# A change to a kernel

A Trainium2 kernel in raw Bass. Each change is traced through the code before it is run; then its result is given, and at the end why.

## The inputs

From the reference program:

~~~python
D_MODEL = 1024
BATCH = 1
SEQ = 512
DEPTH = 1
D_MIX = D_MODEL
D_ATTN = D_MIX // 2
N_ATTN_HEADS = 8
HEAD_DIM = D_ATTN // N_ATTN_HEADS
D_CONV = D_MIX - D_ATTN
CONV_WIDTH = 31
Q_BLOCK = 128
D_IN_PROJ = 3 * D_ATTN + N_ATTN_HEADS + 2 * D_CONV
N_KEYS = 128
N_EXPERTS = N_KEYS * N_KEYS
PEER_HEADS = 8
PEER_QUERY_DIM = 256
PEER_HALF = PEER_QUERY_DIM // 2
PEER_TOPK = 16
PEER_CHUNK = 128
D_PLE = 256
EPS = 1e-6
LN_EPS = 1e-5
kernel_name = "hymba_fox_conformer_peer_layer"
_drawn_inputs = setup_inputs
def setup_inputs(seed: int = 0) -> dict:
    key = jax.random.key(seed)
    ks = jax.random.split(key, 24)
    f32 = jnp.float32
    nrm = lambda k, shape, sc: jax.random.normal(k, shape, f32) * sc
    gain = lambda k, shape: 1.0 + 0.05 * jax.random.normal(k, shape, f32)
    L = DEPTH
    return {
        "x": nrm(ks[0], (BATCH, SEQ, D_MODEL), 1.0),
        "p": nrm(ks[1], (DEPTH, BATCH, SEQ, D_PLE), 1.0),
        "ln_mix": gain(ks[2], (L, D_MODEL)),
        "w_in": nrm(ks[3], (L, D_MODEL, D_IN_PROJ), D_MODEL ** -0.5),
        "b_fgate": 2.0 + 0.5 * jax.random.normal(ks[4], (L, N_ATTN_HEADS), f32),
        "q_norm": gain(ks[5], (L, HEAD_DIM)),
        "k_norm": gain(ks[6], (L, HEAD_DIM)),
        "conv_w": nrm(ks[7], (L, CONV_WIDTH, 1, D_CONV), CONV_WIDTH ** -0.5),
        "conv_b": nrm(ks[8], (L, D_CONV), 0.02),
        "conv_ln_g": gain(ks[9], (L, D_CONV)),
        "conv_ln_b": nrm(ks[10], (L, D_CONV), 0.02),
        "attn_out_norm": gain(ks[11], (L, D_ATTN)),
        "conv_out_norm": gain(ks[12], (L, D_CONV)),
        "w_out": nrm(ks[13], (L, D_MIX, D_MODEL), D_MIX ** -0.5),
        "ln_ffn": gain(ks[14], (L, D_MODEL)),
        "w_peer_q": nrm(ks[15], (L, D_MODEL, PEER_HEADS * PEER_QUERY_DIM), D_MODEL ** -0.5),
        "sub_keys1": nrm(ks[16], (L, N_KEYS, PEER_HALF), PEER_HALF ** -0.5),
        "sub_keys2": nrm(ks[17], (L, N_KEYS, PEER_HALF), PEER_HALF ** -0.5),
        "expert_u": nrm(ks[18], (L, N_EXPERTS, D_MODEL), D_MODEL ** -0.5),
        "expert_v": nrm(ks[19], (L, N_EXPERTS, D_MODEL), PEER_HEADS ** -0.5),
        "ln_pl": gain(ks[20], (L, D_MODEL)),
        "w_pl_gate": nrm(ks[21], (L, D_MODEL, D_MODEL), D_MODEL ** -0.5),
        "w_pl_proj": nrm(ks[22], (L, D_PLE, D_MODEL), D_PLE ** -0.5),
    }
def setup_inputs(seed=0):
    import zlib
    import numpy as np
    out = dict(_drawn_inputs(seed))
    spreads = {}
    factors = {'conv_ln_b': 3.472, 'ln_pl': 8.0}
    for name, (base, spread) in spreads.items():
        noise = np.random.default_rng([zlib.crc32(name.encode()), seed]).standard_normal(out[name].shape)
        drawn = base * np.exp(spread * noise) if base else spread * noise
        out[name] = __import__('jax').numpy.asarray(drawn.astype(out[name].dtype))
    for name, factor in factors.items():
        out[name] = (out[name] * factor).astype(out[name].dtype)
    return out
~~~

## The kernel

This version passes the check below. Parts that the changes do not touch are left out, as marked.

~~~python
from contextlib import ExitStack
import concourse.bass as bass
from concourse import mybir
from concourse.alu_op_type import AluOpType as ALU
F32, F32R, BF16, U32 = mybir.dt.float32, mybir.dt.float32r, mybir.dt.bfloat16, mybir.dt.uint32
ACT = mybir.ActivationFunctionType
AX = mybir.AxisListType
P = 128
D = 1024
S = 512
TT = S // P
KC = D // P
DA = 512
CC = DA // P
H = 8
DH = DA // H
CW = 31
PH = 8
TOP = 16
NK = 128
PLE = 256
EPS, LN_EPS = 1e-6, 1e-5
NEG = -1e38
PROJ = 0
GLU = PROJ + PLE // P
FG = GLU + 2 * CC
QK = FG + 1
VV = QK + 2 * CC
WO = VV + CC
PQ = WO + KC
EU = PQ + 2 * PH
EV = EU + NK
GA = EV + NK
END = GA + KC
RING = 4
LEAD = 3
STEP = 16
CLEAD = 2
CHUNK = 32
GT = 4
GW = GT * CHUNK
UT = 4
UNITS = P // UT
UCHUNK = CHUNK // UT
URING = 4
C_LNMIX, C_LNFFN, C_LNPL, C_YG = 0, KC, 2 * KC, 3 * KC
C_QN = 4 * KC
C_KN = C_QN + 1
C_BF = C_KN + 1
C_CB = C_BF + 1
C_CW = C_CB + CC
C_END = C_CW + CC * CW
N_CONSTS = 26
def slot(s):
    return s % RING
def hybrid_layer(nc, x, pT, stream, cols, rows, keysT, out, act_dram, gate_dram):
    ctx = ExitStack()
    with ctx:
        def sb(name, shape, dt=F32):
            return ctx.enter_context(nc.sbuf_tensor(name, shape, dt))
        def sem(name):
            return ctx.enter_context(nc.semaphore(name))
        xs = sb("xs", [P, TT, D])
# ... lines 64 to 67 left out
        ahi = sb("ahi", [P, KC, S], F32R)
        alo = sb("alo", [P, KC, S], F32R)
        colc = sb("colc", [P, C_END])
        ident = sb("ident", [P, P])
        iota = sb("iota", [P, P])
        epsc = sb("epsc", [P, 2])
        qgain = sb("qgain", [P, 1])
        ss = sb("ss", [P, 4, TT, 2])
        ms = sb("ms", [P, 4, TT, 2])
        sd = sb("sd", [P, 4, TT, 2])
        rs = sb("rs", [P, 4, TT, 2])
        diag = sb("diag", [P, TT, 2, P])
        xf = sb("xf", [P, 2, S])
        junk = sb("junk", [P, D])
        ps = ctx.enter_context(nc.psum_tensor("ps", [P, 8, S], F32))
        front = ctx.enter_context(ExitStack())
        def fb(name, shape, dt=F32):
            return front.enter_context(nc.sbuf_tensor(name, shape, dt))
# ... lines 86 to 105 left out
        with ExitStack() as only_projection:
            def ob(name, shape, dt=F32):
                return only_projection.enter_context(nc.sbuf_tensor(name, shape, dt))
# ... lines 109 to 112 left out
        with ExitStack() as before_attention:
            def ob(name, shape, dt=F32):
                return before_attention.enter_context(nc.sbuf_tensor(name, shape, dt))
# ... lines 116 to 129 left out
        def eb(name, shape, dt=F32):
            return peer.enter_context(nc.sbuf_tensor(name, shape, dt))
# ... lines 132 to 138 left out
        def rb(name, shape, dt=F32):
            return route.enter_context(nc.sbuf_tensor(name, shape, dt))
# ... lines 141 to 158 left out
        def rb(name, shape, dt=F32):
            return gates.enter_context(nc.sbuf_tensor(name, shape, dt))
# ... lines 161 to 183 left out
        qgain_done = sem("qgain_done")
        hi_done, lo_done = sem("hi_done"), sem("lo_done")
        mm_done = sem("mm_done")
        p_hi_done, p_lo_done = sem("p_hi_done"), sem("p_lo_done")
        pp_act, pp_dve = sem("pp_act"), sem("pp_dve")
        NORMS = ("x", "y", "h1", "h2")
        sq_done = {n: sem("sq_" + n) for n in NORMS}
        ms_done = {n: sem("ms_" + n) for n in NORMS}
        sd_done = {n: sem("sd_" + n) for n in NORMS}
        rs_done = {n: sem("rs_" + n) for n in NORMS}
        diag_done = {n: sem("diag_" + n) for n in NORMS}
        tr_done = {n: sem("tr_" + n) for n in NORMS}
        xf_done = {n: sem("xf_" + n) for n in NORMS}
        nhi_done = {n: sem("nhi_" + n) for n in NORMS}
        nlo_done = {n: sem("nlo_" + n) for n in NORMS}
        sig_done, glu_done, conv_done = sem("sig_done"), sem("glu_done"), sem("conv_done")
# ... lines 200 to 204 left out
        logits, max_done, exp_done, pT_tr, pT_done, o_done, rden_done, att_done = (
            sem(n) for n in ("logits", "max_done", "exp_done", "pT_tr", "pT_done", "o_done", "rden_done",
                             "att_done"))
# ... lines 208 to 210 left out
        h1_done, h2_done = sem("h1_done"), sem("h2_done")
# ... lines 212 to 225 left out
        def wait(e, sm, value, g=None, per=STEP):
            e.wait_ge(sm, value if g is None else g * per + value)
        def turn(n, g, per=STEP):
            return n if g is None else g * per + n
        def split_hi(act, s, g=None):
            if s >= END:
                return
            wait(act, w_in[slot(s)], 16 * (s // RING + 1), g, 16 * STEP // RING)
            if s >= RING:
                wait(act, mm_done, s - RING + 1, g)
            act.activation(whi[:, slot(s)], raw[:, slot(s)], ACT.Copy).then_inc(hi_done, 1)
        def split_lo(dve, s, g=None):
            if s >= END:
                return
            wait(dve, hi_done, s + 1, g)
            dve.tensor_tensor(wlo[:, slot(s)], raw[:, slot(s)], whi[:, slot(s)], ALU.subtract).then_inc(lo_done, 1)
        def u_tile(pe, s, bank, g=None):
            wait(pe, lo_done, s + 1, g)
            wh = whi[:, slot(s)].rearrange("p (k c) -> p k c", k=KC)
            wl = wlo[:, slot(s)].rearrange("p (k c) -> p k c", k=KC)
            for k in range(KC):
                pe.matmul(ps[:, bank], wl[:, k], ahi[:, k], start=(k == 0), stop=False)
                pe.matmul(ps[:, bank], wh[:, k], alo[:, k], start=False, stop=False)
                last = pe.matmul(ps[:, bank], wh[:, k], ahi[:, k], start=False, stop=(k == KC - 1))
            last.then_inc(mm_done, 1)
        def v_tile(pe, s, a_hi, a_lo, first, final, g=None):
            wait(pe, lo_done, s + 1, g)
            for t in ((1, 2, 3, 0) if s == EV and first else range(TT)):
                if s == EV and first and t == 0:
                    pe.wait_ge(u_free, 2 * PH + NK)
                tok = slice(t * P, (t + 1) * P)
                for n, (a, w) in enumerate(((a_lo, whi), (a_hi, wlo), (a_hi, whi))):
                    for half in range(2):
                        last = pe.matmul(ps[:, 2 * t + half], a[:, tok], w[:, slot(s), half * S:(half + 1) * S],
                                         start=(first and n == 0), stop=(final and n == 2))
            last.then_inc(mm_done, 1)
        def norm_src(name, t, g):
            if name == "y":
                return (att, yc)[g][:, t]
            return xs[:, t]
        def groups(name):
            return 2 if name == "y" else 1
        def width(name):
            return D // groups(name)
        def norm_act_squares(act, name, t):
            n = NORMS.index(name)
            for g in range(groups(name)):
                act.activation(junk[:, g * width(name):(g + 1) * width(name)], norm_src(name, t, g), ACT.Square,
                               accum_out=ss[:, n, t, g:g + 1]).then_inc(sq_done[name], 1)
        def norm_act_root(act, name, t):
            n, G = NORMS.index(name), groups(name)
            act.wait_ge(ms_done[name], t + 1)
            act.activation(sd[:, n, t, :G], ms[:, n, t, :G], ACT.Sqrt).then_inc(sd_done[name], 1)
        def norm_dve_mean(dve, name, t):
            n, G = NORMS.index(name), groups(name)
            dve.wait_ge(sq_done[name], G * (t + 1))
            dve.tensor_scalar(ms[:, n, t, :G], ss[:, n, t, :G], 1.0 / width(name), EPS, ALU.mult,
                              ALU.add).then_inc(ms_done[name], 1)
        def norm_dve_diag(dve, name, t):
            n, G = NORMS.index(name), groups(name)
            dve.wait_ge(sd_done[name], t + 1)
            dve.reciprocal(rs[:, n, t, :G], sd[:, n, t, :G]).then_inc(rs_done[name], 1)
            dve.wait_ge(rs_done[name], t + 1)
            for g in range(G):
                dve.tensor_scalar(diag[:, t, g], ident[:], rs[:, n, t, g:g + 1], None,
                                  ALU.mult).then_inc(diag_done[name], 1)
        def norm_pe(pe, name, t):
            G = groups(name)
            for b in range(2):
                g = b if G == 2 else 0
                pe.wait_ge(diag_done[name], G * t + g + 1)
                for c in range(4):
                    col = c if G == 2 else 4 * b + c
                    last = pe.matmul(ps[:, 2 * t + b, c * P:(c + 1) * P],
                                     norm_src(name, t, g)[:, col * P:(col + 1) * P], diag[:, t, g],
                                     start=True, stop=True)
                last.then_inc(tr_done[name], 1)
        GAIN = {"x": C_LNMIX, "y": C_YG, "h1": C_LNFFN, "h2": C_LNPL}
        def norm_dst(buf, t, b):
            return buf[:, 4 * b:4 * b + 4, t * P:(t + 1) * P]
        def norm_dve_gain(dve, name, n):
            t, b = n // 2, n % 2
            dve.wait_ge(tr_done[name], n + 1)
            if n >= 2:
                dve.wait_ge(nlo_done[name], n - 1)
            g0 = GAIN[name] + 4 * b
            dve.tensor_tensor(xf[:, n % 2].rearrange("p (c t) -> p c t", c=4),
                              ps[:, n].rearrange("p (c t) -> p c t", c=4),
                              colc[:, g0:g0 + 4].unsqueeze(2).broadcast_to([P, 4, P]),
                              ALU.mult).then_inc(xf_done[name], 1)
        def norm_act_hi(act, name, n):
            act.wait_ge(xf_done[name], n + 1)
            act.activation(norm_dst(ahi, n // 2, n % 2), xf[:, n % 2].rearrange("p (c t) -> p c t", c=4),
                           ACT.Copy).then_inc(nhi_done[name], 1)
        def norm_dve_lo(dve, name, n):
            dve.wait_ge(nhi_done[name], n + 1)
            dve.tensor_tensor(norm_dst(alo, n // 2, n % 2), xf[:, n % 2].rearrange("p (c t) -> p c t", c=4),
                              norm_dst(ahi, n // 2, n % 2), ALU.subtract).then_inc(nlo_done[name], 1)
        def norm_dve_split(dve, name):
            for n in range(2 * TT + 1):
                if n < 2 * TT:
                    norm_dve_gain(dve, name, n)
                if n >= 1:
                    norm_dve_lo(dve, name, n - 1)
        LN_AT = 20
        HEADS = [(q, h) for q in range(TT) for h in range(H)]
        def units(j):
            return [(j - 4) * 4 + i for i in range(4)] if 4 <= j < 4 + UNITS // 4 else []
        block = ctx.enter_context(nc.Block())
        @block.sync
        def _(sp):
            def load(s, g=None):
                if s >= END:
                    return
                if s >= RING:
                    wait(sp, lo_done, s - RING + 1, g)
                sp.dma_start(raw[:, slot(s)], stream[turn(s, g)]).then_inc(w_in[slot(s)], 16)
            sp.dma_start(p_raw[:], pT).then_inc(p_in, 16)
            load(0)
            load(1)
            for t in range(TT):
                sp.dma_start(xs[:, t], x[t * P:(t + 1) * P, :]).then_inc(x_in[t], 16)
            sp.dma_start(colc[:], cols).then_inc(col_in, 16)
            sp.dma_start(lnrows[:], rows).then_inc(row_in, 16)
            for s in range(2, EU):
                load(s)
                if s == WO + 3:
                    sp.wait_ge(nlo_done["y"], 2 * TT)
                    sp.dma_start(kT[:], keysT).then_inc(key_in, 16)
            with sp.Fori(0, NK // STEP) as g:
                for j in range(STEP):
                    load(EU + j, g)
            def load_group(n, g=None):
                b = n % 2
                if g is None:
                    h_src, g_src = act_dram[GT * n:GT * n + GT], gate_dram[:, :, n * GW:(n + 1) * GW]
                else:
                    h_src = act_dram[bass.ds(g * STEP + GT * n, GT)]
                    g_src = gate_dram[:, :, bass.ds(g * (STEP * CHUNK) + n * GW, GW)]
                sp.dma_start(hq[:, b], h_src.rearrange("a p t -> p a t")).then_inc(hq_in[b], 16)
                sp.dma_start(gq[:, b], g_src.rearrange("c p n -> p c n")).then_inc(gq_in[b], 16)
            for s in range(EV, EV + RING - 1):
                load(s)
# ... lines 369 to 399 left out
            def step(ins):
                ins.then_inc(consts, 1)
                n[0] += 1
                if n[0] < N_CONSTS:
                    pool.wait_ge(consts, n[0])
# ... lines 405 to 436 left out
        def _(act):
            def v_copy(n):
                act.wait_ge(v_tr, n + 1)
                act.activation(vt[:, :, n * P:(n + 1) * P], ps[:, 4 + n % 2].rearrange("p (t c) -> p t c", t=TT),
                               ACT.Copy).then_inc(vt_done, 1)
            act.wait_ge(p_in, 16)
            act.activation(p_hi[:], p_raw[:], ACT.Copy).then_inc(p_hi_done, 1)
            for s in range(2):
                split_hi(act, s)
            for t in range(TT):
                act.wait_ge(x_in[t], 16)
                if t >= 1:
                    act.wait_ge(sq_done["x"], t)
                norm_act_squares(act, "x", t)
            for t in range(TT):
                norm_act_root(act, "x", t)
            for s in range(2, RING):
                split_hi(act, s)
            act.wait_ge(mm_done, PROJ + 2)
            for b in range(4):
                act.activation(pp[:, b // 2, (b % 2) * S:(b % 2 + 1) * S], ps[:, b], ACT.Copy).then_inc(pp_act, 1)
            for s in range(RING, GLU + LEAD):
                split_hi(act, s)
            act.wait_ge(col_in, 16)
            for n in range(2 * TT):
                norm_act_hi(act, "x", n)
            act.wait_ge(consts, N_CONSTS)
            for s in range(GLU, WO):
                split_hi(act, s + LEAD)
                if s < FG:
                    if (s - GLU) % 2 == 0:
                        c = (s - GLU) // 2
                        act.wait_ge(mm_done, s + 1)
                        if c >= 2:
                            act.wait_ge(glu_done, c - 1)
                        act.activation(sig[:, c % 2], ps[:, 0], ACT.Sigmoid).then_inc(sig_done, 1)
                elif s == FG:
                    act.wait_ge(mm_done, s + 1)
                    act.activation(fz[:, 0], ps[0:H, 0], ACT.Identity,
                                   bias=colc[0:H, C_BF:C_BF + 1]).then_inc(f_act, 1)
                    act.wait_ge(f_act, 1)
                    act.activation(fz[:, 1], fz[:, 0], ACT.Abs).then_inc(f_act, 1)
# ... lines 479 to 502 left out
            for i in range(len(HEADS) + 1):
# ... lines 504 to 512 left out
                if i < len(HEADS):
# ... lines 514 to 518 left out
                    act.activation(pr[:, i % 3, :n], ps[:, 2 + i % 2, :n], ACT.Exp, bias=nmax[:, i:i + 1],
                                   accum_out=den[:, i:i + 1]).then_inc(exp_done, 1)
                if i >= 1:
                    q, h = HEADS[i - 1]
# ... lines 523 to 525 left out
                        act.wait_ge(o_done, i - 2)
                    act.activation(pT_sb[:, (i - 1) % 2, :n], ps[:, 4 + (i - 1) % 2, :n],
                                   ACT.Copy).then_inc(pT_done, 1)
            for t in range(TT):
                act.wait_ge(att_done, 2 * t + 2)
                act.wait_ge(yc_done, t + 1)
                if t >= 1:
                    act.wait_ge(sq_done["y"], 2 * t)
                norm_act_squares(act, "y", t)
            for t in range(TT):
                norm_act_root(act, "y", t)
            act.wait_ge(mm_done, WO)
            for n in range(2 * TT):
                norm_act_hi(act, "y", n)
            for s in range(WO, WO + KC):
                split_hi(act, s + LEAD)
            for t in range(TT):
                act.wait_ge(h1_done, t + 1)
                if t >= 1:
                    act.wait_ge(sq_done["h1"], t)
                norm_act_squares(act, "h1", t)
            for t in range(TT):
                norm_act_root(act, "h1", t)
            for n in range(2 * TT):
                norm_act_hi(act, "h1", n)
            for s in range(PQ, EU + 1):
                n = s - PQ
                if s < EU:
                    split_hi(act, s + LEAD)
                    act.wait_ge(mm_done, s + 1)
                    if n >= 2:
                        act.wait_ge(sc_mm, n - 1)
                    act.activation(qp[:, n % 2], ps[:, s % 2], ACT.Copy).then_inc(u_free, 1)
                if n >= 1:
                    act.wait_ge(sc_mm, n)
                    act.activation(sc[:, :, (n - 1) * NK:n * NK],
                                   ps[:, 2 + (n - 1) % 2].rearrange("p (t k) -> p t k", t=TT),
                                   ACT.Copy).then_inc(sc_done, 1)
            def gelu(n, g=None):
                wait(act, mm_done, EU + n + 1, g)
                if n >= RING:
                    wait(act, h_stored[n % RING], 16 * (n // RING), g, 16 * STEP // RING)
                act.activation(hout[:, n % RING], ps[:, (EU + n) % 2], ACT.Gelu_apprx_tanh).then_inc(u_free, 1)
                wait(act, u_free, 2 * PH + n + 1, g)
                act.dma_start(act_dram[turn(n, g)], hout[:, n % RING]).then_inc(h_stored[n % RING], 16)
            def routing_turn(it, g=None):
                if it >= 1:
                    wait(act, st_used, it, g, 1)
                act.activation(st[:], sc[:, turn(it, g, 1)].rearrange("p (h k) -> p h k", k=NK),
                               ACT.Copy).then_inc(st_done, 1)
                for j in range(STEP):
                    split_hi(act, EU + it * STEP + j + LEAD, g)
                    gelu(it * STEP + j, g)
                wait(act, vd_done, it + 1, g, 1)
                act.activation(vd[:], vd[:], ACT.Exp).then_inc(vexp_done, 1)
# ... lines 581 to 616 left out
            def coef_hi(m, g=None):
                if m >= NK:
                    return
                wait(act, cf_done, m + 1, g)
                if m >= 4:
                    wait(act, mm_done, EV + m - 3, g)
                act.activation(chi[:, m % 4], cf[:, m % 2], ACT.Copy).then_inc(chi_done, 1)
            def expert_v_turn(it, g=None):
                for j in range(STEP):
                    split_hi(act, EV + it * STEP + j + LEAD, g)
                    coef_hi(it * STEP + j + CLEAD, g)
# ... lines 628 to 632 left out
            with act.Fori(0, NK // STEP - 2) as g:
                expert_v_turn(1, g)
            expert_v_turn(NK // STEP - 1)
            for t in range(TT):
                act.wait_ge(h2_done, t + 1)
                if t >= 1:
                    act.wait_ge(sq_done["h2"], t)
                norm_act_squares(act, "h2", t)
            for t in range(TT):
                norm_act_root(act, "h2", t)
            for n in range(2 * TT):
                norm_act_hi(act, "h2", n)
            for s in range(GA, END):
                split_hi(act, s + LEAD)
            act.wait_ge(mm_done, END)
            for n in range(2 * TT):
                if n >= 2:
                    act.wait_ge(ov_done, n - 1)
                act.activation(sg[:, n % 2], ps[:, n], ACT.Sigmoid).then_inc(sg_done, 1)
        @block.vector
        def _(dve):
            dve.wait_ge(p_hi_done, 1)
            dve.tensor_tensor(p_lo[:], p_raw[:], p_hi[:], ALU.subtract).then_inc(p_lo_done, 1)
            for s in range(2):
                split_lo(dve, s)
# ... lines 658 to 662 left out
            for s in range(2, RING):
                split_lo(dve, s)
            dve.wait_ge(mm_done, PROJ + 2)
            for b in range(4, 8):
                dve.tensor_copy(pp[:, b // 2, (b % 2) * S:(b % 2 + 1) * S], ps[:, b]).then_inc(pp_dve, 1)
            for s in range(RING, GLU + LEAD):
                split_lo(dve, s)
            dve.wait_ge(col_in, 16)
            dve.tensor_scalar(qgain[:], colc[:, C_QN:C_QN + 1], DH ** -0.5, None, ALU.mult).then_inc(qgain_done, 1)
            norm_dve_split(dve, "x")
            conv = [0]
            def conv_taps(count, channels):
                for _ in range(count):
                    n = conv[0]
                    if n >= channels * CW:
                        return
                    conv[0] += 1
                    c, w = n // CW, n % CW
                    src = glu[:, c, w:w + S]
                    tap = colc[:, C_CW + c * CW + w:C_CW + c * CW + w + 1]
                    if w == 0:
                        dve.wait_ge(glu_done, c + 1)
                        dve.tensor_scalar(cy[:, c], src, tap, colc[:, C_CB + c:C_CB + c + 1], ALU.mult,
                                          ALU.add).then_inc(conv_done, 1)
                    else:
                        dve.wait_ge(conv_done, n)
                        dve.scalar_tensor_tensor(cy[:, c], src, tap, cy[:, c], ALU.mult,
                                                 ALU.add).then_inc(conv_done, 1)
# ... lines 691 to 701 left out
            def qk_norm(n):
                dve.wait_ge(qk_rms, n + 1)
                dve.wait_ge(qgain_done, 1)
                gain = colc[:, C_KN:C_KN + 1] if n % 2 else qgain[:]
                dve.scalar_tensor_tensor(qk[:, n], qk[:, n], gain, ps[:, 2 + n % 2], ALU.mult,
                                         ALU.mult).then_inc(qk_done, 1)
# ... lines 708 to 735 left out
            def heads_out(q, b):
                k, hs = 2 * q + b, slice(q * H + 4 * b, q * H + 4 * b + 4)
                dve.wait_ge(exp_done, hs.stop)
                dve.reciprocal(rden[:, hs], den[:, hs]).then_inc(rden_done, 1)
                dve.wait_ge(rden_done, k + 1)
                dve.wait_ge(o_done, hs.stop)
                dve.tensor_tensor(att[:, q, 4 * b * DH:4 * (b + 1) * DH].rearrange("p (h d) -> p h d", h=4),
                                  ps[:, 6 + b, 0:4 * DH].rearrange("p (h d) -> p h d", h=4),
                                  rden[:, hs].unsqueeze(2).broadcast_to([P, 4, DH]),
                                  ALU.mult).then_inc(att_done, 1)
            def ln_center(t):
                dve.wait_ge(cy_tr, t + 1)
                dve.bn_stats(bn[:, t], ps[:, t % 2]).then_inc(ln_stat, 1)
                dve.wait_ge(ln_stat, t + 1)
                dve.bn_aggr(mv[:, t], bn[:, t]).then_inc(ln_mean, 1)
                dve.wait_ge(ln_mean, t + 1)
                dve.tensor_scalar(yc[:, t], ps[:, t % 2], mv[:, t, 0:1], None, ALU.subtract).then_inc(ln_sub, 1)
            def ln_scale(t):
                if t == 0:
                    dve.wait_ge(lsd_done, 1)
                    dve.reciprocal(lrs[:], lsd[:]).then_inc(lrs_done, 1)
                    dve.wait_ge(lrs_done, 1)
                    dve.wait_ge(row_in, 16)
                dve.scalar_tensor_tensor(yc[:, t], yc[:, t], lrs[:, t:t + 1], lnrows[:, 0], ALU.mult,
                                         ALU.mult).then_inc(ln_gain, 1)
                dve.wait_ge(ln_gain, t + 1)
                dve.tensor_tensor(yc[:, t], yc[:, t], lnrows[:, 1], ALU.add).then_inc(ln_out, 1)
            def swish(t):
                dve.wait_ge(csg_done, t + 1)
                dve.tensor_tensor(yc[:, t], yc[:, t], csg[:, t % 2], ALU.mult).then_inc(yc_done, 1)
# ... lines 766 to 784 left out
                norm_dve_mean(dve, "y", t)
            for t in range(TT):
                norm_dve_diag(dve, "y", t)
            norm_dve_split(dve, "y")
            for s in range(WO, WO + KC):
                split_lo(dve, s + LEAD)
            dve.wait_ge(mm_done, WO + KC)
            for t in range(TT):
                dve.tensor_tensor(xs[:, t].rearrange("p (b n) -> p b n", b=2), ps[:, 2 * t:2 * t + 2],
                                  xs[:, t].rearrange("p (b n) -> p b n", b=2), ALU.add).then_inc(h1_done, 1)
            for t in range(TT):
                norm_dve_mean(dve, "h1", t)
            for t in range(TT):
                norm_dve_diag(dve, "h1", t)
            norm_dve_split(dve, "h1")
            for s in range(PQ, EU):
                split_lo(dve, s + LEAD)
            dve.wait_ge(sc_done, 2 * PH)
            def routing_turn(it, g=None):
                n = [0]
                def step(ins):
                    n[0] += 1
                    ins.then_inc(rt_a, 1)
                    return n[0]
                def need(k):
                    dve.wait_ge(rt_a, k)
# ... lines 811 to 822 left out
                def candidates(h0):
                    shape = [P, PH // 2, TOP, TOP]
                    return step(dve.tensor_tensor(
                        cand[:], v16[:, h0:h0 + 4, 0].unsqueeze(3).broadcast_to(shape),
                        v16[:, h0:h0 + 4, 1].unsqueeze(2).broadcast_to(shape), ALU.add))
# ... lines 828 to 890 left out
                def step(k, ins):
                    ins.then_inc(parts_done, 1)
                    wait(dve, parts_done, 6 * it + k, g, 6)
# ... lines 894 to 918 left out
            def gate_turn(it, g=None):
                for j in range(STEP):
                    split_lo(dve, EU + (TT + it) * STEP + j + LEAD, g)
                    if j == 3:
                        key_and_gate_parts(it, g)
                    for u in units(j + 1):
                        one_hot_rows(u, it, g)
# ... lines 926 to 928 left out
            def coef(m):
                b, e = (m // GT) % 2, m % GT
                return (hq[:, b, e].rearrange("p (c t) -> p c t", c=S // CHUNK),
                        gq[:, b, :, e * CHUNK:(e + 1) * CHUNK])
# ... lines 933 to 944 left out
            def coef_lo(m, g=None):
                if m >= NK:
                    return
                wait(dve, chi_done, m + 1, g)
                dve.tensor_tensor(clo[:, m % 4], cf[:, m % 2], chi[:, m % 4], ALU.subtract).then_inc(clo_done, 1)
            def expert_v_turn(it, g=None):
                for j in range(STEP):
                    split_lo(dve, EV + it * STEP + j + LEAD, g)
                    coef_make(it * STEP + j + CLEAD, g)
                    coef_lo(it * STEP + j + CLEAD, g)
# ... lines 955 to 960 left out
            with dve.Fori(0, NK // STEP - 2) as g:
                expert_v_turn(1, g)
            expert_v_turn(NK // STEP - 1)
            dve.wait_ge(mm_done, GA)
            for t in range(TT):
                dve.tensor_tensor(xs[:, t].rearrange("p (b n) -> p b n", b=2), ps[:, 2 * t:2 * t + 2],
                                  xs[:, t].rearrange("p (b n) -> p b n", b=2), ALU.add).then_inc(h2_done, 1)
            for t in range(TT):
                norm_dve_mean(dve, "h2", t)
            for t in range(TT):
                norm_dve_diag(dve, "h2", t)
            norm_dve_split(dve, "h2")
            for s in range(GA, END):
                split_lo(dve, s + LEAD)
            for n in range(2 * TT):
                t, half = n // 2, n % 2
                part = slice(half * S, (half + 1) * S)
                dve.wait_ge(sg_done, n + 1)
                dve.tensor_tensor(sg[:, n % 2], sg[:, n % 2], pp[:, t, part], ALU.mult).then_inc(sgp_pre, 1)
                dve.wait_ge(sgp_pre, n + 1)
                if n >= 4:
                    dve.wait_ge(out_done[n % 4], 16 * (n // 4))
                dve.tensor_tensor(ov[:, n % 4], sg[:, n % 2], xs[:, t, part], ALU.add).then_inc(ov_done, 1)
        @block.tensor
        def _(pe):
# ... lines 986 to 989 left out
            pe.wait_ge(pp_dve, 4)
            for t in range(TT):
                norm_pe(pe, "x", t)
            pe.wait_ge(nlo_done["x"], 2 * TT)
            def qk_squares(n):
                pe.wait_ge(sqk_done, n + 1)
                pe.matmul(ps[0:2 * H, 2], blk[:, n], sq[:, n % 2], start=(n == 0),
                          stop=(n == 2 * CC - 1)).then_inc(qk_sum, 1)
            def qk_spread(n):
                pe.wait_ge(r3_done, 6)
                if n == 0:
                    pe.wait_ge(rt_done, 1)
                if n >= 2:
                    pe.wait_ge(qk_done, n - 1)
                pe.matmul(ps[:, 2 + n % 2], selq[:, n], r3[:], start=True, stop=True).then_inc(qk_rms, 1)
            def v_transpose(n):
                pe.wait_ge(vT_done, n + 1)
                if n >= 2:
                    pe.wait_ge(vt_done, n - 1)
                for t in range(TT):
                    last = pe.transpose(ps[:, 4 + n % 2, t * P:(t + 1) * P], vT[:, n % 2, t * P:(t + 1) * P], ident[:])
                last.then_inc(v_tr, 1)
# ... lines 1012 to 1037 left out
            def att_logits(i):
                q, h = HEADS[i]
                n, rows_h = (q + 1) * P, slice((h % 2) * DH, (h % 2 + 1) * DH)
                bank = ps[:, 2 + i % 2]
                if i >= 2:
                    pe.wait_ge(exp_done, i - 1)
                pe.matmul(bank[:, :n], qk[rows_h, 2 * (h // 2), q * P:(q + 1) * P], qk[rows_h, 2 * (h // 2) + 1, :n],
                          start=True, stop=False)
                pe.matmul(bank[:, :n], self_[:, h], f3[:, :n], start=False, stop=False)
                pe.matmul(bank[:, n - P:n], identb[:], negmask[:], start=False, stop=True).then_inc(logits, 1)
            def att_transpose(i):
                q, h = HEADS[i]
                pe.wait_ge(exp_done, i + 1)
                if i >= 2:
                    pe.wait_ge(pT_done, i - 1)
                for k in range(q + 1):
                    last = pe.transpose(ps[:, 4 + i % 2, k * P:(k + 1) * P], pr[:, i % 3, k * P:(k + 1) * P], ident[:])
                last.then_inc(pT_tr, 1)
# ... lines 1056 to 1068 left out
            for i in range(len(HEADS) + 2):
# ... lines 1070 to 1075 left out
                if LN_AT <= i < LN_AT + TT:
# ... lines 1077 to 1080 left out
                    for c in range(CC):
                        last = pe.transpose(ps[:, t % 2, c * P:(c + 1) * P], cy[:, c, t * P:(t + 1) * P], ident[:])
                    last.then_inc(cy_tr, 1)
            pe.wait_ge(att_done, 2 * TT)
            for t in range(TT):
                norm_pe(pe, "y", t)
            pe.wait_ge(nlo_done["y"], 2 * TT)
            for s in range(WO, PQ):
                v_tile(pe, s, ahi[:, s - WO], alo[:, s - WO], s == WO, s == PQ - 1)
            for t in range(TT):
                norm_pe(pe, "h1", t)
            pe.wait_ge(nlo_done["h1"], 2 * TT)
            pe.wait_ge(key_in, 16)
            for s in range(PQ, EU + 1):
                n = s - PQ
# ... lines 1096 to 1108 left out
            def expert_u(n, g=None):
                wait(pe, u_free, 2 * PH + n - 1, g)
                u_tile(pe, EU + n, (EU + n) % 2, g)
# ... lines 1112 to 1137 left out
            pe.wait_ge(g_out, UNITS * TT)
            def expert_v_turn(it, g=None):
                for j in range(STEP):
                    m = it * STEP + j
                    wait(pe, clo_done, m + 1, g)
                    v_tile(pe, EV + m, chi[:, m % 4], clo[:, m % 4], m == 0, m == NK - 1, g)
            expert_v_turn(0)
            with pe.Fori(0, NK // STEP - 2) as g:
                expert_v_turn(1, g)
            expert_v_turn(NK // STEP - 1)
            for t in range(TT):
                if t == 0:
                    pe.wait_ge(h2_done, TT)
                norm_pe(pe, "h2", t)
            pe.wait_ge(nlo_done["h2"], 2 * TT)
            for s in range(GA, END):
                v_tile(pe, s, ahi[:, s - GA], alo[:, s - GA], s == GA, s == END - 1)
def kernel(**inputs):
    import numpy as np
    import concourse.bacc as bacc
    from concourse.bass_utils import run_bass_kernel_spmd as run
    a = {k: np.asarray(v) for k, v in inputs.items()}
    depth, batch = a["ln_mix"].shape[0], a["x"].shape[0]
    assert depth == 1 and batch == 1 and a["x"].shape[1:] == (S, D)
    def k_major(w):
        return w.reshape(KC, P, P).transpose(1, 0, 2).reshape(P, D)
    w_in = a["w_in"][0]
    at = 3 * DA + H
    col = lambda c0: k_major(w_in[:, c0:c0 + P])
    stream = np.zeros((END, P, D), np.float32)
    stream[PROJ:GLU] = a["w_pl_proj"][0].reshape(-1, P, D)
    for c in range(CC):
        stream[GLU + 2 * c] = col(at + DA + c * P)
        stream[GLU + 2 * c + 1] = col(at + c * P)
        stream[QK + 2 * c] = col(c * P)
        stream[QK + 2 * c + 1] = col(DA + c * P)
        stream[VV + c] = col(2 * DA + c * P)
    stream[FG].reshape(P, KC, P)[:, :, :H] = w_in[:, 3 * DA:at].reshape(KC, P, H).transpose(1, 0, 2)
    stream[WO:PQ] = a["w_out"][0].reshape(KC, P, D)
    for m in range(2 * PH):
        stream[PQ + m] = k_major(a["w_peer_q"][0][:, m * P:(m + 1) * P])
    stream[EU:EV] = a["expert_u"][0].reshape(NK, NK, KC, P).transpose(0, 3, 2, 1).reshape(NK, P, D)
    stream[EV:GA] = a["expert_v"][0].reshape(NK, NK, D)
    stream[GA:END] = a["w_pl_gate"][0].reshape(KC, P, D)
    cols = np.zeros((P, C_END), np.float32)
    for c0, n in ((C_LNMIX, "ln_mix"), (C_LNFFN, "ln_ffn"), (C_LNPL, "ln_pl")):
        cols[:, c0:c0 + KC] = a[n][0].reshape(KC, P).T
    cols[:, C_YG:C_YG + CC] = a["attn_out_norm"][0].reshape(CC, P).T
    cols[:, C_YG + CC:C_YG + KC] = a["conv_out_norm"][0].reshape(CC, P).T
    cols[:, C_QN] = np.concatenate([a["q_norm"][0]] * 2)
    cols[:, C_KN] = np.concatenate([a["k_norm"][0]] * 2)
    cols[:H, C_BF] = a["b_fgate"][0]
    cols[:, C_CB:C_CB + CC] = a["conv_b"][0].reshape(CC, P).T
    cols[:, C_CW:] = a["conv_w"][0][:, 0].reshape(CW, CC, P).transpose(2, 1, 0).reshape(P, CC * CW)
    rows = np.stack([a["conv_ln_g"][0], a["conv_ln_b"][0]])
    arrays = {
        "x_in": a["x"][0],
        "p_in": a["p"][0, 0].T.reshape(PLE // P, P, S).transpose(1, 0, 2),
        "stream_in": stream,
        "cols_in": cols,
        "rows_in": np.broadcast_to(rows, (P, 2, DA)),
        "keys_in": np.stack([a["sub_keys1"][0].T, a["sub_keys2"][0].T], 1),
    }
    arrays = {k: np.ascontiguousarray(v) for k, v in arrays.items()}
    nc = bacc.Bacc("TRN2", target_bir_lowering=False, num_devices=1)
    aps = [nc.dram_tensor(k, v.shape, F32, kind="ExternalInput").ap() for k, v in arrays.items()]
    out = nc.dram_tensor("layer_out", (S, D), F32, kind="ExternalOutput").ap()
    act_dram = nc.dram_tensor("act_dram", (NK, P, S), F32, kind="Internal").ap()
    gate_dram = nc.dram_tensor("gate_dram", (S // CHUNK, P, NK * CHUNK), F32, kind="Internal").ap()
    hybrid_layer(nc, *aps, out, act_dram, gate_dram)
    r = run(nc, [arrays], core_ids=[0])
    return np.asarray(r.results[0]["layer_out"]).reshape(1, S, D)
~~~

## The check

Each version is built for the chip and then run in the instruction-level simulator with its race detector on. The run must end, and the outputs must be finite and agree with the reference within bounds. A version can fail by a data race, a semaphore race, a deadlock, NaN or inf, wrong values, a read of memory that it has not written, or a refusal by the build. The simulator fills memory that was never written with NaN and refuses most reads of bytes that still belong to an earlier tile.

## Change 1, to the kernel above

~~~diff
--- before.py
+++ after.py
@@ -77,7 +77,7 @@
         sd = sb("sd", [P, 4, TT, 2])
         rs = sb("rs", [P, 4, TT, 2])
         diag = sb("diag", [P, TT, 2, P])
-        xf = sb("xf", [P, 2, S])
+        warm = sb("warm", [P, 1])
         junk = sb("junk", [P, D])
         ps = ctx.enter_context(nc.psum_tensor("ps", [P, 8, S], F32))
         front = ctx.enter_context(ExitStack())
@@ -184,6 +184,7 @@
         qgain_done = sem("qgain_done")
         hi_done, lo_done = sem("hi_done"), sem("lo_done")
         mm_done = sem("mm_done")
+        rows_done = sem("rows_done")
         p_hi_done, p_lo_done = sem("p_hi_done"), sem("p_lo_done")
         pp_act, pp_dve = sem("pp_act"), sem("pp_dve")
         NORMS = ("x", "y", "h1", "h2")
@@ -193,7 +194,6 @@
         rs_done = {n: sem("rs_" + n) for n in NORMS}
         diag_done = {n: sem("diag_" + n) for n in NORMS}
         tr_done = {n: sem("tr_" + n) for n in NORMS}
-        xf_done = {n: sem("xf_" + n) for n in NORMS}
         nhi_done = {n: sem("nhi_" + n) for n in NORMS}
         nlo_done = {n: sem("nlo_" + n) for n in NORMS}
         sig_done, glu_done, conv_done = sem("sig_done"), sem("glu_done"), sem("conv_done")
@@ -258,7 +258,14 @@
                     for half in range(2):
                         last = pe.matmul(ps[:, 2 * t + half], a[:, tok], w[:, slot(s), half * S:(half + 1) * S],
                                          start=(first and n == 0), stop=(final and n == 2))
+                if final and s >= WO and t < TT - 1:
+                    last.then_inc(rows_done, 1)
             last.then_inc(mm_done, 1)
+        def wait_rows(e, s, t):
+            if t < TT - 1:
+                e.wait_ge(rows_done, (TT - 1) * (PQ - 1, GA - 1, END - 1).index(s) + t + 1)
+            else:
+                e.wait_ge(mm_done, s + 1)
         def norm_src(name, t, g):
             if name == "y":
                 return (att, yc)[g][:, t]
@@ -267,18 +274,23 @@
             return 2 if name == "y" else 1
         def width(name):
             return D // groups(name)
-        def norm_act_squares(act, name, t):
+        squares = {n: 0 for n in NORMS}
+        def norm_act_squares(act, name, t, gs=None):
             n = NORMS.index(name)
-            for g in range(groups(name)):
-                act.activation(junk[:, g * width(name):(g + 1) * width(name)], norm_src(name, t, g), ACT.Square,
-                               accum_out=ss[:, n, t, g:g + 1]).then_inc(sq_done[name], 1)
+            for g in range(groups(name)) if gs is None else gs:
+                half = squares[name] % groups(name)
+                if squares[name] >= groups(name):
+                    act.wait_ge(sq_done[name], squares[name] - groups(name) + 1)
+                squares[name] += 1
+                act.activation(junk[:, half * width(name):(half + 1) * width(name)], norm_src(name, t, g),
+                               ACT.Square, accum_out=ss[:, n, t, g:g + 1]).then_inc(sq_done[name], 1)
         def norm_act_root(act, name, t):
             n, G = NORMS.index(name), groups(name)
             act.wait_ge(ms_done[name], t + 1)
             act.activation(sd[:, n, t, :G], ms[:, n, t, :G], ACT.Sqrt).then_inc(sd_done[name], 1)
         def norm_dve_mean(dve, name, t):
             n, G = NORMS.index(name), groups(name)
-            dve.wait_ge(sq_done[name], G * (t + 1))
+            dve.wait_ge(sq_done[name], G * (TT if name == "y" else t + 1))
             dve.tensor_scalar(ms[:, n, t, :G], ss[:, n, t, :G], 1.0 / width(name), EPS, ALU.mult,
                               ALU.add).then_inc(ms_done[name], 1)
         def norm_dve_diag(dve, name, t):
@@ -303,30 +315,44 @@
         GAIN = {"x": C_LNMIX, "y": C_YG, "h1": C_LNFFN, "h2": C_LNPL}
         def norm_dst(buf, t, b):
             return buf[:, 4 * b:4 * b + 4, t * P:(t + 1) * P]
-        def norm_dve_gain(dve, name, n):
-            t, b = n // 2, n % 2
-            dve.wait_ge(tr_done[name], n + 1)
-            if n >= 2:
-                dve.wait_ge(nlo_done[name], n - 1)
-            g0 = GAIN[name] + 4 * b
-            dve.tensor_tensor(xf[:, n % 2].rearrange("p (c t) -> p c t", c=4),
-                              ps[:, n].rearrange("p (c t) -> p c t", c=4),
-                              colc[:, g0:g0 + 4].unsqueeze(2).broadcast_to([P, 4, P]),
-                              ALU.mult).then_inc(xf_done[name], 1)
-        def norm_act_hi(act, name, n):
-            act.wait_ge(xf_done[name], n + 1)
-            act.activation(norm_dst(ahi, n // 2, n % 2), xf[:, n % 2].rearrange("p (c t) -> p c t", c=4),
-                           ACT.Copy).then_inc(nhi_done[name], 1)
-        def norm_dve_lo(dve, name, n):
-            dve.wait_ge(nhi_done[name], n + 1)
-            dve.tensor_tensor(norm_dst(alo, n // 2, n % 2), xf[:, n % 2].rearrange("p (c t) -> p c t", c=4),
-                              norm_dst(ahi, n // 2, n % 2), ALU.subtract).then_inc(nlo_done[name], 1)
-        def norm_dve_split(dve, name):
-            for n in range(2 * TT + 1):
-                if n < 2 * TT:
-                    norm_dve_gain(dve, name, n)
-                if n >= 1:
-                    norm_dve_lo(dve, name, n - 1)
+        def norm_act_hi(act, name, t):
+            for k in range(KC):
+                if k % 4 == 0:
+                    act.wait_ge(tr_done[name], 2 * t + k // 4 + 1)
+                last = act.activation(ahi[:, k, t * P:(t + 1) * P],
+                                      ps[:, 2 * t + k // 4, k % 4 * P:(k % 4 + 1) * P],
+                                      ACT.Copy, scale=colc[:, GAIN[name] + k:GAIN[name] + k + 1])
+                if k % 4 == 3:
+                    last.then_inc(nhi_done[name], 1)
+        def norm_dve_lo(dve, name, t):
+            for k in range(KC):
+                if k % 4 == 0:
+                    dve.wait_ge(nhi_done[name], 2 * t + k // 4 + 1)
+                last = dve.scalar_tensor_tensor(
+                    alo[:, k, t * P:(t + 1) * P], ps[:, 2 * t + k // 4, k % 4 * P:(k % 4 + 1) * P],
+                    colc[:, GAIN[name] + k:GAIN[name] + k + 1], ahi[:, k, t * P:(t + 1) * P], ALU.mult, ALU.subtract)
+            last.then_inc(nlo_done[name], 1)
+        def norm_act(act, name, ready):
+            act.activation(warm[:], epsc[:, 0:1], ACT.Sqrt)
+            for i in range(TT + 2):
+                if 1 <= i <= TT:
+                    norm_act_root(act, name, i - 1)
+                if i < TT:
+                    act.wait_ge(ready, i + 1)
+                    norm_act_squares(act, name, i)
+                if i >= 2:
+                    norm_act_hi(act, name, i - 2)
+        def norm_dve(dve, name, s, ready):
+            for i in range(TT + 2):
+                if i < TT:
+                    wait_rows(dve, s, i)
+                    dve.tensor_tensor(xs[:, i].rearrange("p (b n) -> p b n", b=2), ps[:, 2 * i:2 * i + 2],
+                                      xs[:, i].rearrange("p (b n) -> p b n", b=2), ALU.add).then_inc(ready, 1)
+                if 1 <= i <= TT:
+                    norm_dve_mean(dve, name, i - 1)
+                    norm_dve_diag(dve, name, i - 1)
+                if i >= 2:
+                    norm_dve_lo(dve, name, i - 2)
         LN_AT = 20
         HEADS = [(q, h) for q in range(TT) for h in range(H)]
         def units(j):
@@ -350,7 +376,7 @@
             for s in range(2, EU):
                 load(s)
                 if s == WO + 3:
-                    sp.wait_ge(nlo_done["y"], 2 * TT)
+                    sp.wait_ge(nlo_done["y"], TT)
                     sp.dma_start(kT[:], keysT).then_inc(key_in, 16)
             with sp.Fori(0, NK // STEP) as g:
                 for j in range(STEP):
@@ -445,8 +471,6 @@
                 split_hi(act, s)
             for t in range(TT):
                 act.wait_ge(x_in[t], 16)
-                if t >= 1:
-                    act.wait_ge(sq_done["x"], t)
                 norm_act_squares(act, "x", t)
             for t in range(TT):
                 norm_act_root(act, "x", t)
@@ -458,8 +482,8 @@
             for s in range(RING, GLU + LEAD):
                 split_hi(act, s)
             act.wait_ge(col_in, 16)
-            for n in range(2 * TT):
-                norm_act_hi(act, "x", n)
+            for t in range(TT):
+                norm_act_hi(act, "x", t)
             act.wait_ge(consts, N_CONSTS)
             for s in range(GLU, WO):
                 split_hi(act, s + LEAD)
@@ -526,28 +550,24 @@
                         act.wait_ge(o_done, i - 2)
                     act.activation(pT_sb[:, (i - 1) % 2, :n], ps[:, 4 + (i - 1) % 2, :n],
                                    ACT.Copy).then_inc(pT_done, 1)
-            for t in range(TT):
-                act.wait_ge(att_done, 2 * t + 2)
+                if i == len(HEADS) - 2:
+                    act.wait_ge(att_done, 2 * (TT - 1))
+                    for t in range(TT - 1):
+                        norm_act_squares(act, "y", t, [0])
+            act.activation(warm[:], epsc[:, 0:1], ACT.Sqrt)
+            for t in range(TT):
                 act.wait_ge(yc_done, t + 1)
-                if t >= 1:
-                    act.wait_ge(sq_done["y"], 2 * t)
-                norm_act_squares(act, "y", t)
+                norm_act_squares(act, "y", t, [1])
+            act.wait_ge(att_done, 2 * TT)
+            norm_act_squares(act, "y", TT - 1, [0])
             for t in range(TT):
                 norm_act_root(act, "y", t)
             act.wait_ge(mm_done, WO)
-            for n in range(2 * TT):
-                norm_act_hi(act, "y", n)
+            for t in range(TT):
+                norm_act_hi(act, "y", t)
             for s in range(WO, WO + KC):
                 split_hi(act, s + LEAD)
-            for t in range(TT):
-                act.wait_ge(h1_done, t + 1)
-                if t >= 1:
-                    act.wait_ge(sq_done["h1"], t)
-                norm_act_squares(act, "h1", t)
-            for t in range(TT):
-                norm_act_root(act, "h1", t)
-            for n in range(2 * TT):
-                norm_act_hi(act, "h1", n)
+            norm_act(act, "h1", h1_done)
             for s in range(PQ, EU + 1):
                 n = s - PQ
                 if s < EU:
@@ -633,19 +653,12 @@
             with act.Fori(0, NK // STEP - 2) as g:
                 expert_v_turn(1, g)
             expert_v_turn(NK // STEP - 1)
-            for t in range(TT):
-                act.wait_ge(h2_done, t + 1)
-                if t >= 1:
-                    act.wait_ge(sq_done["h2"], t)
-                norm_act_squares(act, "h2", t)
-            for t in range(TT):
-                norm_act_root(act, "h2", t)
-            for n in range(2 * TT):
-                norm_act_hi(act, "h2", n)
+            norm_act(act, "h2", h2_done)
+            act.activation(warm[:], epsc[:, 0:1], ACT.Sigmoid)
             for s in range(GA, END):
                 split_hi(act, s + LEAD)
-            act.wait_ge(mm_done, END)
             for n in range(2 * TT):
+                wait_rows(act, END - 1, n // 2)
                 if n >= 2:
                     act.wait_ge(ov_done, n - 1)
                 act.activation(sg[:, n % 2], ps[:, n], ACT.Sigmoid).then_inc(sg_done, 1)
@@ -669,7 +682,8 @@
                 split_lo(dve, s)
             dve.wait_ge(col_in, 16)
             dve.tensor_scalar(qgain[:], colc[:, C_QN:C_QN + 1], DH ** -0.5, None, ALU.mult).then_inc(qgain_done, 1)
-            norm_dve_split(dve, "x")
+            for t in range(TT):
+                norm_dve_lo(dve, "x", t)
             conv = [0]
             def conv_taps(count, channels):
                 for _ in range(count):
@@ -785,18 +799,11 @@
                 norm_dve_mean(dve, "y", t)
             for t in range(TT):
                 norm_dve_diag(dve, "y", t)
-            norm_dve_split(dve, "y")
+            for t in range(TT):
+                norm_dve_lo(dve, "y", t)
             for s in range(WO, WO + KC):
                 split_lo(dve, s + LEAD)
-            dve.wait_ge(mm_done, WO + KC)
-            for t in range(TT):
-                dve.tensor_tensor(xs[:, t].rearrange("p (b n) -> p b n", b=2), ps[:, 2 * t:2 * t + 2],
-                                  xs[:, t].rearrange("p (b n) -> p b n", b=2), ALU.add).then_inc(h1_done, 1)
-            for t in range(TT):
-                norm_dve_mean(dve, "h1", t)
-            for t in range(TT):
-                norm_dve_diag(dve, "h1", t)
-            norm_dve_split(dve, "h1")
+            norm_dve(dve, "h1", PQ - 1, h1_done)
             for s in range(PQ, EU):
                 split_lo(dve, s + LEAD)
             dve.wait_ge(sc_done, 2 * PH)
@@ -961,15 +968,7 @@
             with dve.Fori(0, NK // STEP - 2) as g:
                 expert_v_turn(1, g)
             expert_v_turn(NK // STEP - 1)
-            dve.wait_ge(mm_done, GA)
-            for t in range(TT):
-                dve.tensor_tensor(xs[:, t].rearrange("p (b n) -> p b n", b=2), ps[:, 2 * t:2 * t + 2],
-                                  xs[:, t].rearrange("p (b n) -> p b n", b=2), ALU.add).then_inc(h2_done, 1)
-            for t in range(TT):
-                norm_dve_mean(dve, "h2", t)
-            for t in range(TT):
-                norm_dve_diag(dve, "h2", t)
-            norm_dve_split(dve, "h2")
+            norm_dve(dve, "h2", GA - 1, h2_done)
             for s in range(GA, END):
                 split_lo(dve, s + LEAD)
             for n in range(2 * TT):
@@ -990,7 +989,7 @@
             pe.wait_ge(pp_dve, 4)
             for t in range(TT):
                 norm_pe(pe, "x", t)
-            pe.wait_ge(nlo_done["x"], 2 * TT)
+            pe.wait_ge(nlo_done["x"], TT)
             def qk_squares(n):
                 pe.wait_ge(sqk_done, n + 1)
                 pe.matmul(ps[0:2 * H, 2], blk[:, n], sq[:, n % 2], start=(n == 0),
@@ -1084,12 +1083,12 @@
             pe.wait_ge(att_done, 2 * TT)
             for t in range(TT):
                 norm_pe(pe, "y", t)
-            pe.wait_ge(nlo_done["y"], 2 * TT)
+            pe.wait_ge(nlo_done["y"], TT)
             for s in range(WO, PQ):
                 v_tile(pe, s, ahi[:, s - WO], alo[:, s - WO], s == WO, s == PQ - 1)
             for t in range(TT):
                 norm_pe(pe, "h1", t)
-            pe.wait_ge(nlo_done["h1"], 2 * TT)
+            pe.wait_ge(nlo_done["h1"], TT)
             pe.wait_ge(key_in, 16)
             for s in range(PQ, EU + 1):
                 n = s - PQ
@@ -1146,10 +1145,8 @@
                 expert_v_turn(1, g)
             expert_v_turn(NK // STEP - 1)
             for t in range(TT):
-                if t == 0:
-                    pe.wait_ge(h2_done, TT)
                 norm_pe(pe, "h2", t)
-            pe.wait_ge(nlo_done["h2"], 2 * TT)
+            pe.wait_ge(nlo_done["h2"], TT)
             for s in range(GA, END):
                 v_tile(pe, s, ahi[:, s - GA], alo[:, s - GA], s == GA, s == END - 1)
 def kernel(**inputs):
~~~

### Trace

1. Inventory, in diff order.
- `xf` and `xf_done` go. `warm` [P,1] and `rows_done` come in.
- `v_tile` increments `rows_done` after t=0..2 of a final tile, and `wait_rows` reads it.
- `norm_act_squares` counts its calls and rotates `junk` halves. The y mean waits for all 8 squares.
- ACT now writes `ahi` straight from PSUM with a gain `scale`. DVE writes `alo` from PSUM, `colc` and `ahi`.
- `norm_act`/`norm_dve` pipeline h1 and h2 over t.
- `nlo_done` now counts to TT, in the sync and PE waits.
- Three y squares move into the head loop. The final sigmoids wait by rows. PE loses its `h2_done` wait.

2. Storage and names. `xf` was 2*512*4 = 4096 bytes per partition and `warm` is 4, so space shrinks. Every printed use of `xf`, `xf_done`, `norm_dve_gain` and `norm_dve_split` is replaced.

3. Does `rows_done` count exactly? The line is `if final and s >= WO and t < TT - 1`. The `final` tiles are the projection's last, PQ-1, GA-1 and END-1, and the projection lies below WO. In the Fori, `expert_v_turn(1, g)` has m = 16..31, never 127, so no increment repeats there. GA-1 comes from the last turn with m = 127. Increments are therefore 1..3, 4..6 and 7..9. `wait_rows` asks 3*index+t+1: 1,2,3, then 4,5,6, then 7,8,9. Row 3 asks `mm_done` s+1, which is PQ, GA or END. PE alone increments, and the Trainium skill's PSUM page says matmuls complete in program order, so each value names one tile row.

4. Reading row 0 while PE works on row 1. After the increment for t=0, banks 0 and 1 have had their last matmul of that tile. PE goes on to banks 2 and 3, DVE's add reads 0 and 1. For t=2 the pairs are 4,5 against 6,7. The banks differ, so no collision arises. The end sigmoids read bank n after row n//2, likewise apart from PE.

5. May `norm_pe` overwrite a bank that the add still reads, now that the `h2_done` wait is gone? For t=0, PE waits `diag_done` >= 1. That diag waits `sd_done` 1, which needs `ms_done` 1, `sq_done` 1 and `ready` 1, the increment on the add of row 0. The same chain covers PE's read of `xs[:, 0]`. For t=3 it runs through `ready` 4. The removed wait is implied.

6. Deadlock in the pipeline. Trip 0: DVE adds row 0, ACT squares it. Trip 1: DVE adds row 1, computes mean 0, and waits sd 1; ACT starts with root 0, supplying it, then squares 1. Trip 2: DVE adds 2, means 1, waits sd 2; ACT's root 1 supplies that, then `ready` 3 is already on its way, squares 2 follow, then hi 0 waits `tr_done` 1 and 2. PE gives these after its v_tile and diag 0. DVE's lo 0 waits nhi 1 and 2. Trip 4: root 3, hi 2, lo 2. Trip 5: hi 3, lo 3. Every wait points to work issued earlier on the other queue, so the cycle does not close.

7. The PSUM split by ACT and DVE. `norm_act_hi` reads bank 2t for k=0..3 and increments at k=3, then bank 2t+1. `norm_dve_lo` waits nhi 2t+1 before bank 2t and 2t+2 before bank 2t+1. For t=0: DVE on bank 0 while ACT is on bank 1; for t=3, banks 6 and 7. Only the fourth activation carries the increment; the PSUM page says ScalarE and VectorE queues are strict FIFO, and an engine-attached update fires on completion, so the earlier three are covered. `nlo_done` sits on the eighth DVE instruction, one per t, and reaches 4 = TT in every name. PE's next bank writes and the `kT` load wait for that.

8. Are `ahi` and `alo` free when overwritten? For h1, hi 0 waits `tr_done` 1, issued after PE's last WO tile, which is the last reader. For y, `mm_done` >= WO remains. For h2 the transpose follows all expert tiles. alo follows nhi. All are ordered.

9. Operands. `ACT.Copy` with a [P,1] fp32 `scale`: ACTIVATE takes per-partition scale pointers. The DVE form has one PSUM tensor, one SBUF tensor and an SBUF pointer scalar, all from partition 0, so it satisfies the one-PSUM-input limit. The values are ps*gain rounded into `ahi`, and ps*gain - ahi, as before. Gain columns: k = 4b+c matches `norm_pe`'s columns for x, h1 and h2, and for y bank b holds att then conv, matching C_YG+k. `col_in` precedes both x users.

10. `junk` reuse. For y, G=2: squares 0 and 1 take the two halves; number 2 returns to half 0 and waits `sq_done` >= 1; number 7 takes half 1 and waits 6, whose increment belongs to number 5, the previous user. For x and h1 call t waits t, as the removed outer lines did. Across names, the last square is followed by root's `ms_done`, which needs it. The order att 0..2, yc 0..3, att 3 is harmless because every y mean waits 8.

11. Early y squares at i = 30: `act.wait_ge(att_done, 6)`. Could DVE need later ACT work first? `heads_out(2, 1)` needs exp 24 and o 24; ACT has issued exp 31 and pT 30 by then. Where DVE calls `heads_out` is left out, so its lag is not shown; a lag above six heads would be needed to close a cycle. `att` rows 0..2 are written once att_done is 6.

12. `warm` has no increment and no reader. Its four writes are all ACT's: y, h1, h2, then the sigmoid one. Between any two lie squares whose `sq_done` DVE needs before the `ms_done` that ACT waits on. FIFO completion carries the warm write along, so the pairs are ordered. Input `epsc` is presumably set up under `consts`, awaited earlier by ACT; its writing line is left out.

13. Early `sg` writes. Their allocation is left out; ACT has passed `tr_done` of h2, after PE's last expert tile, so former expert buffers are finished. DVE's `ov` follows `sg_done`.

14. Weighing. No printed line leaves an unordered access, a wrong count or a cycle. The riskiest new access is DVE's `xs` add reading banks 0 and 1 before the final tile ends; `last.then_inc(rows_done, 1)` with the bank separation closes it, and `diag_done` guards the overwrite. Residual doubt rests on the unseen DVE head schedule. The forecast is a pass.

Verdict before the run: it passes the check (chance of passing: 87 in 100).

### Result

The version passed the check.

## Why change 1 passed

A near version failed with a data race:

~~~text
PsumBankConflict: PSUM bank conflict (core 0): DVE READ(ps) and the earlier Activation READ(ps) both use PSUM bank 0, partitions 0-31, and nothing orders them: the earlier instruction is Activation instruction #22 and engine DVE is only synchronized with Activation instructions through #19.
Prior Instruction I-705 : ACT Activation out=[dt.float32r@ahi_set+1536:[[4096, 128], [1, 128]]] in=[dt.float32@ps_set+384:[[4096, 128], [1, 128]], 0, dt.float32@colc_set+3:[[163, 128], [1, 1]], 0] func=ActivationFunctionType.Copy  update:S[nhi_x]++1
[cut]
~~~

From that version to this one:

~~~diff
--- before.py
+++ after.py
@@ -320,9 +320,13 @@
                 if k % 4 == 0:
                     act.wait_ge(tr_done[name], 2 * t + k // 4 + 1)
-                act.activation(ahi[:, k, t * P:(t + 1) * P], ps[:, 2 * t + k // 4, k % 4 * P:(k % 4 + 1) * P],
-                               ACT.Copy, scale=colc[:, GAIN[name] + k:GAIN[name] + k + 1]).then_inc(nhi_done[name], 1)
+                last = act.activation(ahi[:, k, t * P:(t + 1) * P],
+                                      ps[:, 2 * t + k // 4, k % 4 * P:(k % 4 + 1) * P],
+                                      ACT.Copy, scale=colc[:, GAIN[name] + k:GAIN[name] + k + 1])
+                if k % 4 == 3:
+                    last.then_inc(nhi_done[name], 1)
         def norm_dve_lo(dve, name, t):
             for k in range(KC):
-                dve.wait_ge(nhi_done[name], KC * t + k + 1)
+                if k % 4 == 0:
+                    dve.wait_ge(nhi_done[name], 2 * t + k // 4 + 1)
                 last = dve.scalar_tensor_tensor(
                     alo[:, k, t * P:(t + 1) * P], ps[:, 2 * t + k // 4, k % 4 * P:(k % 4 + 1) * P],
~~~

The easiest place to break was the new split, where ACT and DVE both read the transposed PSUM bank. For t = 0, `norm_act_hi` reads bank 0 at k = 0..3 and bank 1 at k = 4..7, and `norm_dve_lo` reads the same banks.

The rule comes from the skill's PSUM page: two engines on one bank and quadrant collide, reads against reads included. The message applies it.

The near version put `then_inc(nhi_done[name], 1)` on every activation, and DVE waited `KC * t + k + 1`. DVE could therefore start k = 0 after one activation, with ACT still at k = 1..3 of bank 0. The message shows this: the blamed activation, I-705, reads `ps_set+384`, which is k = 3. It is #22, and DVE was synchronized only through #19, which is likely k = 0.

In the passing version only `if k % 4 == 3:` increments, and DVE waits `2 * t + k // 4 + 1` at k % 4 == 0. DVE enters a bank only after ACT's fourth read of it, when ACT moves to the next bank. At t = 3 the pair is banks 6 and 7. PE writes the banks again after `nlo_done` reaches TT.

On a chip. No chip run of this version is shown, and a pass in the simulator leaves that open.

The trace in hindsight. The forecast was right. Step 7 decided it: it traced the increment at k=3 and the bank separation that the near version lacked. Step 14 nevertheless named the `xs` add under `rows_done` as the riskiest access; the near run shows that the hi/lo bank sharing was the one that broke.

No step's conclusion fails, but step 5's last sentence says too much: before `norm_pe` of t = 0 the chain gives only `h2_done` >= 2, not the removed TT, and what holds is that each row's own add comes before PE overwrites its banks. Step 7's cover for the first three activations is an inference: the skill states FIFO queues and updates on completion, not in-order completion across ACTIVATEs.

Steps 11, 12 and 13 rested partly on left-out lines (the `heads_out` calls, the writer of `epsc`, the allocation of `sg`); step 3 did for the projection's calls. The pass settles these for the simulator only.

To carry over. When a change lets ScalarE and VectorE both read one PSUM bank directly, check that the semaphore releases the second engine after the first engine's last access to that bank, not after the single slice it needs.
